# A change to a kernel

A Trainium2 kernel in raw Bass. Each change is traced through the code before it is run; then its result is given, and at the end why.

## The inputs

From the reference program:

~~~python
D_MODEL = 1024
BATCH = 1
SEQ = 1024
DEPTH = 2
N_ATTN_HEADS = 4
QK_NOPE_DIM = 128
QK_ROPE_DIM = 64
QK_HEAD_DIM = QK_NOPE_DIM + QK_ROPE_DIM
V_HEAD_DIM = 128
Q_RANK = 256
KV_RANK = 128
ATTN_WIDTH = N_ATTN_HEADS * V_HEAD_DIM
ROPE_THETA = 10000.0
Q_BLOCK = 128
CONV_CH = 512
CONV_WIDTH = 31
CONV_PAD = CONV_WIDTH // 2
D_MIX = ATTN_WIDTH + CONV_CH
IN_WIDTH = Q_RANK + KV_RANK + QK_ROPE_DIM + 2 * CONV_CH
N_EXPERTS = 16
CAPACITY_FACTOR = 2
EXPERT_FF = 1024
N_MOD = 6
EPS = 1e-6
DEPTH_2 = 1
HG_HEADS = 4
HG_KDIM = 128
HG_VDIM = 128
HG_WIDTH = HG_HEADS * HG_KDIM
CHUNK = 32
LRU_WIDTH = 512
LRU_BLOCKS = 8
LRU_BLOCK_DIM = LRU_WIDTH // LRU_BLOCKS
CONV_WIDTH_2 = 4
LRU_C = 8.0
D_MIX_2 = HG_WIDTH + LRU_WIDTH
D_IN = 4 * HG_WIDTH + 2 * LRU_WIDTH
D_FF = -(-8 * D_MODEL // (3 * 256)) * 256
_drawn_inputs = setup_inputs
def setup_inputs(seed=0):
    out = dict(first_inputs(seed))
    for name, value in second_inputs(seed + 1).items():
        if name != "x":
            out[name + "_2"] = value
    return out
def setup_inputs(seed=0):
    import zlib
    import numpy as np
    out = dict(_drawn_inputs(seed))
    spreads = {}
    factors = {'norm1_g': 4.03,
     'b_ada': 3.274,
     'q_latent_g': 8.0,
     'kv_latent_g': 4.405,
     'q_head_g': 8.0,
     'k_head_g': 8.0,
     'conv_b': 6.992,
     'conv_norm_g': 3.014,
     'conv_norm_b': 8.0,
     'norm2_g': 2.926,
     'mix_norm_w_2': 3.621,
     'hg_norm_w_2': 24.519,
     'lru_ba_2': 47.559,
     'lru_bx_2': 29.464,
     'ffn_norm_w_2': 13.245,
     'final_norm_w_2': 7.475,
     'conv_b_2': 4.688}
    for name, (base, spread) in spreads.items():
        noise = np.random.default_rng([zlib.crc32(name.encode()), seed]).standard_normal(out[name].shape)
        drawn = base * np.exp(spread * noise) if base else spread * noise
        out[name] = __import__('jax').numpy.asarray(drawn.astype(out[name].dtype))
    for name, factor in factors.items():
        out[name] = (out[name] * factor).astype(out[name].dtype)
    return out
~~~

## The kernel

This version passes the check below. Parts that the changes do not touch are left out, as marked.

~~~python
from contextlib import ExitStack, contextmanager
import numpy as np
import concourse.bass as bass
from concourse import mybir
F32 = mybir.dt.float32
F32R = mybir.dt.float32r
I32 = mybir.dt.int32
U32 = mybir.dt.uint32
ALU = mybir.AluOpType
ACT = mybir.ActivationFunctionType
AX = mybir.AxisListType
P = 128
S = 1024
D = 1024
DT = D // P
# ... lines 16 to 51 left out
HG = 4
# ... lines 53 to 87 left out
    def wait(self, n=None):
# ... lines 89 to 92 left out
def build(nc, A, stop=99, depth=DEPTH):
    sem_names = {}
    with ExitStack() as top:
        def sb(name, shape, dt=F32, ctx=top):
            return ctx.enter_context(nc.sbuf_tensor(name, shape, dt))
# ... lines 98 to 129 left out
        sq_sum = sb("sq_sum", [P, S])
# ... lines 131 to 141 left out
        def setup():
            with ExitStack() as ctx:
# ... lines 144 to 161 left out
                zeroed, sq_done, sq_added = sem("su_zeroed"), sem("su_sq_done"), sem("su_sq_added")
                mod_cols = psum[:, 7, 0:DEPTH * N_MOD * DT].rearrange("p (i b j) -> p i b j", b=ADA_BUFS, j=HALF // P)
                with nc.Block() as block:
# ... lines 165 to 185 left out
                    def _(pe):
                        pe.sem_inc(rows_turned, 1)
                        pe.sem_inc(w_used, 4)
# ... lines 189 to 211 left out
                    def _(act):
# ... lines 213 to 223 left out
                        for k in range(DT):
                            if k >= 2:
                                act.wait_ge(sq_added, max(1, k - 2))
                            act.activation(red[:, k % 2, :], x[:, k, :], ACT.Square).then_inc(sq_done, 1)
# ... lines 228 to 237 left out
                    def _(dve):
                        ch = Chain(dve, dve_step)
                        dve.sem_inc(w_lo, 2 * ADA_BUFS)
# ... lines 241 to 263 left out
                        for k in range(1, DT):
                            dve.wait_ge(sq_done, k + 1)
                            if k > 1:
                                dve.wait_ge(sq_added, k - 1)
                            dve.tensor_tensor(sq_sum[:], red[:, 0, :] if k == 1 else sq_sum[:], red[:, k % 2, :],
                                              ALU.add).then_inc(sq_added, 1)
# ... lines 270 to 283 left out
        def norm_tensors(tag, ctx, room=None):
# ... lines 285 to 297 left out
        def norm_pe(pe, t):
            token_sums(pe, psum[:, 0, 0:TB], sq_sum).then_inc(t["summed"], 1)
# ... lines 300 to 308 left out
        def split_tensors(tag, K, ctx):
# ... lines 310 to 312 left out
            for n in ("loaded", "split", "done", "read"):
# ... lines 314 to 320 left out
        def split_tile(eng, w, b, n):
# ... lines 322 to 324 left out
            eng.wait_ge(w["done"][b], used)
# ... lines 326 to 328 left out
        def split_tiles(pool, w, pairs):
            for b in range(2):
                pool.sem_inc(w["split"][b], 1)
# ... lines 332 to 340 left out
        def linear(pe, x_hi, x_lo, K, w, pairs, inputs, between=None):
            for b in range(2):
                pe.sem_inc(w["done"][b], 1)
            for part in range(2):
                if part and between is not None:
                    between()
                for b in range(2):
# ... lines 348 to 354 left out
                    if part:
                        mm.then_inc(w["done"][b], 1)
            with pe.Fori(1, pairs) as i:
                for b in range(2):
# ... lines 359 to 363 left out
                    mm.then_inc(w["done"][b], 1)
        def tile_of(t):
            return lambda n: t[bass.ds(n, 1)].rearrange("a p (k m) -> p (a k) m", m=P)
        def layer(l):
            with ExitStack() as ctx:
# ... lines 369 to 374 left out
                gate = (modl[:, 2, :], modl[:, 5, :])
                with ExitStack() as mixing:
# ... lines 377 to 395 left out
                    if stop > 3:
                        conv_norm_and_mix(l, lc, mix, gate[0])
                if stop > 4:
                    with own_semaphores():
                        experts_part(l, gain, shift[1], gate[1])
        def conv_taps(dve, lc, y, mix, step, done):
            at = [done]
            def more(n):
                for _ in range(n):
                    j, t = divmod(at[0], TAPS_PAD)
                    if t and at[0] > done:
                        dve.wait_ge(step, at[0] - done)
# ... lines 408 to 412 left out
        def project(l, lcols, modl, gain, lc, shift, lat, y, mix):
            with ExitStack() as ctx:
# ... lines 415 to 419 left out
                done, read = w["done"], w["read"]
# ... lines 421 to 423 left out
                with nc.Block() as block:
# ... lines 425 to 439 left out
                    def _(act):
                        act.sem_inc(read[0], 1)
# ... lines 442 to 450 left out
                        with act.Fori(0, CT) as j:
                            act.wait_ge(done[0], j + 2)
                            act.wait_ge(read[1], j + 1)
                            act.activation(sig, banks(0), ACT.Sigmoid).then_inc(read[0], 1)
                        with act.Fori(0, 2) as i:
                            for b in range(2):
                                act.wait_ge(done[b], i + CT + 2)
# ... lines 458 to 460 left out
                    def _(dve):
                        dve.sem_inc(read[1], 1)
# ... lines 463 to 483 left out
                        for j in range(CT):
                            dve.wait_ge(done[1], j + 2)
# ... lines 486 to 494 left out
        def heads(l, lc, lat, q, y, mix):
            q_nope, q_rope, k_nope, k_rope, v = q["q_nope"], q["q_rope"], q["k_nope"], q["k_rope"], q["v"]
            k_hi, k_lo, k_parts = q["k_hi"], q["k_lo"], q["k_parts"]
            with ExitStack() as ctx:
# ... lines 499 to 505 left out
                sq, rot = mix[:, 0:2, :], mix[:, 2, :]
# ... lines 507 to 510 left out
                names = ("w_in", "sq_done", "q_added", "lat_summed", "lat_root", "lat_rstd", "diag_done", "spread_done", "lat_done",
                         "summed", "prod", "raw_done", "v_prod", "v_copied", "row_root", "root_turned", "rstd", "q_scaled",
                         "turned", "sin_part", "cos_part", "roped", "k_done", "k_rounded", "k_split", "rope_split", "conv_step")
                (w_in, sq_done, q_added, lat_summed, lat_rooted, lat_inverted, diag_done, spread_done, lat_done,
# ... lines 515 to 526 left out
                with nc.Block() as block:
# ... lines 528 to 535 left out
                    def _(act):
                        for k in range(4):
# ... lines 538 to 541 left out
                            act.activation(sq[:, k % 2, :], lat[:, k, :], ACT.Square).then_inc(sq_done, 1)
# ... lines 543 to 545 left out
                        for n in range(len(tiles)):
# ... lines 547 to 549 left out
                            act.activation(sq[:, n % 2, :], banks(2 * (n % 2)), ACT.Square).then_inc(sq_done, 1)
# ... lines 551 to 577 left out
                    def _(dve):
# ... lines 579 to 581 left out
                        dve.wait_ge(sq_done, 2)
                        dve.tensor_tensor(sq[:, 0, :], sq[:, 0, :], sq[:, 1, :], ALU.add).then_inc(q_added, 1)
# ... lines 584 to 593 left out
                        dve.wait_ge(sq_done, 4)
# ... lines 595 to 604 left out
                        for n, (kind, j) in enumerate(tiles):
                            dve.wait_ge(sq_done, 5 + n)
# ... lines 607 to 636 left out
                    def _(pe):
                        def head_squares(n, k, first, last):
                            for half in range(2):
                                mm = pe.matmul(psum[0:2 * HEADS, 6 + half, :], sel[:, n, :], sq[:, k, half * HALF:(half + 1) * HALF],
# ... lines 641 to 652 left out
                        token_sums(pe, lat_sums[:, 0:TB], sq[:, 0, :]).then_inc(lat_summed, 1)
                        pe.wait_ge(sq_done, 3)
                        token_sums(pe, lat_sums[:, TB:2 * TB], sq[:, 0, :]).then_inc(lat_summed, 1)
                        pe.wait_ge(sq_done, 4)
# ... lines 657 to 664 left out
                        for n, (kind, j) in enumerate(tiles):
                            if n >= 2:
                                pe.wait_ge(sq_done, 3 + n)
# ... lines 668 to 677 left out
                            if n:
                                pe.wait_ge(sq_done, 4 + n)
                                head_squares(n - 1, (n - 1) % 2, False, False)
                        pe.wait_ge(sq_done, 4 + len(tiles))
# ... lines 682 to 702 left out
        def attend(lc, y, mix, q):
            q_nope, q_rope, v = q["q_nope"], q["q_rope"], q["v"]
            k_hi, k_lo, k_parts = q["k_hi"], q["k_lo"], q["k_parts"]
            with ExitStack() as ctx:
# ... lines 707 to 730 left out
                with nc.Block() as block:
# ... lines 732 to 773 left out
                    def _(pe):
# ... lines 775 to 783 left out
                        for b in range(2):
                            pe.sem_inc(pv_done[b], 1)
# ... lines 786 to 806 left out
                    @block.scalar
                    def _(act):
                        def exps(h, slot, g, blk):
                            act.wait_ge(neg_done, g + 1)
                            act.activation(probs[:, slot, :], score_slot(slot), ACT.Exp, bias=neg_max[:, slot:slot + 1],
                                           scale=q["q_scale"][:, h, blk], accum_out=row_sum[:, slot:slot + 1]).then_inc(exp_done, 1)
                        for b in range(2):
                            act.sem_inc(copied[b], 1)
                            act.sem_inc(out_copied[b], 1)
                        exps(0, 0, 0, slice(0, 1))
                        exps(1, 1, 1, slice(0, 1))
                        with act.Fori(0, TB) as blk:
                            nxt = (blk + 1) % TB
                            for h in range(HEADS):
                                g = HEADS * blk + h
                                slot = h % 2
                                act.wait_ge(pv_done[slot], 2 * blk + h // 2 + 1)
                                for b in range(2):
                                    act.wait_ge(turned[b], g + 1)
                                    act.copy(probs_t[:, slot, b * (TB // 2):(b + 1) * (TB // 2), :],
                                             psum[:, 4 + b, :].rearrange("p (t m) -> p t m", m=P)).then_inc(copied[b], 1)
                                exps((h + 2) % HEADS, slot, g + 2, bass.ds(blk if h < 2 else nxt, 1))
                                act.wait_ge(pv_done[slot], 2 * blk + h // 2 + 2)
                                act.copy(mix[:, h, bass.ds(blk * P, P)], psum[:, 6 + slot, 0:P]).then_inc(out_copied[slot], 1)
                    @block.vector
                    def _(dve):
                        def maxima(h, slot, g, blk):
                            dve.wait_ge(scores_done, g + 1)
                            dve.reduce_max(row_max[:, slot:slot + 1], score_slot(slot), AX.X).then_inc(maxes, 1)
                            dve.wait_ge(maxes, g + 1)
                            dve.tensor_scalar(neg_max[:, slot:slot + 1], row_max[:, slot:slot + 1], q["q_neg"][:, h, blk], None,
                                              ALU.mult).then_inc(neg_done, 1)
                        def normalise(slot, g):
                            dve.wait_ge(exp_done, g + 1)
                            dve.reciprocal(inv_sum[:, slot:slot + 1], row_sum[:, slot:slot + 1]).then_inc(inv_done, 1)
                            dve.wait_ge(inv_done, g + 1)
                            dve.tensor_scalar(probs[:, slot, :], probs[:, slot, :], inv_sum[:, slot:slot + 1], None,
                                              ALU.mult).then_inc(probs_done, 1)
                        def conv_tap(blk, t):
                            if t:
                                dve.wait_ge(conv_step, n_conv * blk + t + 1)
                            tile, tap = (CT - 1, HEADS * blk + t) if t < HEADS else (CT - 2, blk + TAPS_PAD - TB)
                            acc = mix[:, HEADS + tile, :]
                            src = y[:, tile, bass.ds(tap, S)]
                            dve.scalar_tensor_tensor(out=acc, in0=src, scalar=taps[:, t:t + 1], in1=acc,
                                                     op0=ALU.mult, op1=ALU.add).then_inc(conv_step, 1)
                        dve.sem_inc(conv_step, 1)
                        maxima(0, 0, 0, slice(0, 1))
                        maxima(1, 1, 1, slice(0, 1))
                        normalise(0, 0)
                        with dve.Fori(0, TB) as blk:
                            nxt = (blk + 1) % TB
                            dve.wait_ge(taps_in, 2 * blk + 2)
                            dve.wait_ge(conv_step, n_conv * blk + 1)
                            for h in range(HEADS):
                                g = HEADS * blk + h
                                slot = h % 2
                                conv_tap(blk, h)
                                if h == HEADS - 1:
                                    conv_tap(blk, HEADS)
                                normalise(1 - slot, g + 1)
                                maxima((h + 2) % HEADS, slot, g + 2, bass.ds(blk if h < 2 else nxt, 1))
        def conv_norm_and_mix(l, lc, mix, gate):
            with ExitStack() as ctx:
                sq = sb("cn_sq", [P, 2, S], F32, ctx)
                acc = sb("cn_acc", [P, S], F32, ctx)
                stat = sb("cn_stat", [P, 2, TB], F32, ctx)
                diag = sb("cn_diag", [P, TB, P], F32, ctx)
                w = split_tensors("lo", DT, ctx)
                mix_hi, mix_lo = (sb(f"lo_mix_{n}", [P, DT, S], F32R, ctx) for n in ("hi", "lo"))
                names = ("means", "centred", "sq", "added", "var_sum", "root", "rstd", "diag", "spread", "scaled", "silu", "hi", "lo", "sq_done",
                         "sq_added")
                (means, centred, sq_done, added, var_sum, root, rstd, diag_done, spread_done, scaled, silu, hi_done,
                 lo_done, x_sq_done, x_sq_added) = [sem("cn_" + n) for n in names]
                rows = [mix[:, HEADS + j, :] for j in range(CT)]
                mean_banks, spread_banks, var_cols = banks(2), banks(6), psum[:, 2, 0:TB]
                tiles = tile_of(A["w_out"])
                with nc.Block() as block:
                    @block.sync
                    def _(sp):
# ... lines 887 to 893 stand in the diff
                        def variance():
                            pe.wait_ge(added, CT - 1)
                            token_sums(pe, var_cols, acc).then_inc(var_sum, 1)
                            spread(pe, spread_banks, diag, diag_done).then_inc(spread_done, 1)
                        for half in range(2):
                            for j in range(CT):
                                mm = pe.matmul(bank(2 + half), ones, rows[j][:, half * HALF:(half + 1) * HALF],
                                               start=j == 0, stop=j == CT - 1)
                        mm.then_inc(means, 1)
                        linear(pe, mix_hi, mix_lo, DT, w, DT // 2, lo_done, variance)
                    @block.vector
                    def _(dve):
                        def low_part(k):
                            dve.wait_ge(hi_done, k + 1)
                            dve.tensor_tensor(mix_lo[:, k, :], mix[:, k, :], mix_hi[:, k, :].bitcast(F32),
                                              ALU.subtract).then_inc(lo_done, 1)
                        def add(j):
                            dve.wait_ge(sq_done, j + 1)
                            if j > 1:
                                dve.wait_ge(added, j - 1)
                            dve.tensor_tensor(acc[:], sq[:, 0, :] if j == 1 else acc[:], sq[:, j % 2, :], ALU.add).then_inc(added, 1)
                        for b in range(2):
                            dve.sem_inc(w["read"][b], 1)
                        for k in range(HEADS):
                            low_part(k)
                        dve.wait_ge(means, 1)
                        for j in range(CT):
                            dve.scalar_tensor_tensor(out=rows[j], in0=mean_banks, scalar=-1.0 / CONV_CH, in1=rows[j],
                                                     op0=ALU.mult, op1=ALU.add).then_inc(centred, 1)
                            if j >= 2:
                                add(j - 1)
                        add(CT - 1)
                        dve.wait_ge(root, 1)
                        dve.reciprocal(stat[:, 1, :], stat[:, 0, :]).then_inc(rstd, 1)
                        dve.wait_ge(rstd, 1)
                        for b in range(TB):
                            dve.tensor_scalar(diag[:, b, :], ident, stat[:, 1, b:b + 1], None, ALU.mult).then_inc(diag_done, 1)
                        dve.wait_ge(spread_done, 1)
                        for j in range(CT):
                            dve.tensor_tensor(rows[j], rows[j], spread_banks, ALU.mult).then_inc(scaled, 1)
                            if j >= 2:
                                low_part(HEADS + j - 2)
                        for j in (CT - 2, CT - 1):
                            low_part(HEADS + j)
                        add_to_x(dve, w["done"], w["read"], gate, (sq, x_sq_done, x_sq_added))
                    @block.scalar
                    def _(act):
                        for k in range(HEADS):
                            act.copy(mix_hi[:, k, :], mix[:, k, :]).then_inc(hi_done, 1)
                        for j in range(CT):
                            act.wait_ge(centred, j + 1)
                            if j >= 2:
                                act.wait_ge(added, max(1, j - 2))
                            act.activation(sq[:, j % 2, :], rows[j], ACT.Square).then_inc(sq_done, 1)
                        act.wait_ge(var_sum, 1)
                        act.activation(stat[:, 0, :], var_cols, ACT.Sqrt, bias=EPS, scale=1.0 / CONV_CH).then_inc(root, 1)
                        for j in range(CT):
                            act.wait_ge(scaled, j + 1)
                            act.activation(rows[j], rows[j], ACT.Silu, scale=lc("conv_g")[:, j:j + 1],
# ... lines 953 to 959 stand in the diff
                mix_hi, mix_lo = (sb(f"{tag}_mix_{n}", [P, DT, S], F32R, ctx) for n in ("hi", "lo"))
                sq = sb(f"{tag}_sq", [P, 2, S], F32, ctx)
                hi_done, lo_done, x_back, sq_done, sq_added = [sem(f"{tag}_{n}") for n in (
                    "hi_done", "lo_done", "x_back", "sq_done", "sq_added")]
                with nc.Block() as block:
                    @block.sync
                    def _(sp):
                        for b in range(2):
                            sp.dma_start(w["raw"][b][:], tiles(b)).then_inc(w["loaded"][b], 16)
                        sp.wait_ge(lo_done, DT)
                        back(sp).then_inc(x_back, 16)
                        with sp.Fori(1, DT // 2) as i:
                            for b in range(2):
                                sp.wait_ge(w["split"][b], 2 * i + 1)
# ... lines 974 to 986 stand in the diff
                    @block.vector
                    def _(dve):
                        for b in range(2):
                            dve.sem_inc(w["read"][b], 1)
                        for k in range(DT):
                            dve.wait_ge(hi_done, k + 1)
                            dve.tensor_tensor(mix_lo[:, k, :], rows(k), mix_hi[:, k, :].bitcast(F32),
# ... lines 994 to 1006 stand in the diff
                    xn = x[:, bass.ds(2 * i + b, 1), :].rearrange("p a s -> p (a s)")
                    if gate is None:
                        ins = dve.tensor_tensor(xn, banks(4 * b), xn, ALU.add)
                    else:
# ... lines 1011 to 1020 stand in the diff
                slot_gate = sb("slot_gate", [P, EXPERTS], F32, ctx)
                with ExitStack() as running:
                    raw = [sb(f"ex_raw{i}", [P, 4, HALF], F32, running) for i in range(RAW)]
                    hi, lo = ([sb(f"ex_{n}{i}", [P, 4, HALF], F32R, running) for i in range(SPLIT_EARLY)] for n in ("hi", "lo"))
                    loaded = [sem(f"ex_loaded{i}") for i in range(RAW)]
                    w_hi, w_lo = sem("ex_w_hi"), sem("ex_w_lo")
                    pieces = (expert_pieces(l), raw, hi, lo, loaded, w_hi, w_lo)
                    route(l, gain, shift, slots, slot_gate, pieces)
                    if stop > 5:
                        run_experts(slots, slot_gate, pieces)
                if stop > 5:
                    combine(gate)
        def load_ahead(sp, e, j, pieces):
            load_piece, raw, _, _, loaded, _, w_lo = pieces
            split = sp.snap(sp.to_reg(PIECES * e + j + 1))
            sp.wait_ge(w_lo, 1)
            sp.wait_ge(w_lo, split)
            ahead = j + RAW
            load_piece(sp, raw[j % RAW], e + ahead // PIECES, ahead % PIECES).then_inc(loaded[j % RAW], 16)
        def route(l, gain, shift, slots, slot_gate, pieces):
            load_piece, raw, hi, lo, loaded, w_hi, w_lo = pieces
            with ExitStack() as ctx:
                h = sb("rt_h", [P, DT, S], F32, ctx)
                rows = sb("rt_rows", [P, 2, D], F32, ctx)
                t = norm_tensors("n2", ctx, rows[:, 0, :])
                w_r = sb("w_r", [P, DT, EXPERTS], F32, ctx)
                logit = sq_sum[0:EXPERTS, :]
                aff = sb("aff", [P, TB, EXPERTS], F32, ctx)
                stat = sb("rt_stat", [P, 3, TB], F32, ctx)
                assert CAP == P and S // 2 == HALF
                halves = sb("rt_halves", [P, TB // 2, 2, EXPERTS], F32, ctx)
                aff_t = sq_sum[0:2 * EXPERTS, 0:HALF]
                best = sb("best", [2 * EXPERTS, CAP], F32, ctx)
                place = sb("place", [2 * EXPERTS, CAP], U32, ctx)
                place_f = sb("place_f", [2 * EXPERTS, CAP], F32, ctx)
                chosen = sb("chosen", [P, 2, 2, EXPERTS], F32, ctx)
                pick = sb("rt_pick", [P, 3, EXPERTS], F32, ctx)
                part = sb("rt_part", [P, 2, DT, P], F32, ctx)
                names = ("w_in", "scaled", "h_ready", "logits", "logit_copied", "turned", "soft", "exp_done", "aff_done",
                         "aff_turned", "aff_copied", "step", "place_done", "back", "chosen", "flipped", "slots_done", "zeroed", "rows_out")
                (w_in, scaled, h_ready, logits, logit_copied, turned, soft, exp_done, aff_done, aff_turned, aff_copied, step,
                 place_done, back, chosen_done, flipped, slots_done, zeroed, rows_out) = [sem("rt_" + n) for n in names]
                part_in = [sem(f"rt_part_in{b}") for b in range(2)]
                row_turned = [sem(f"rt_row_turned{b}") for b in range(2)]
                row_copied = [sem(f"rt_row_copied{b}") for b in range(2)]
                flip_psum = psum[:, 4, 0:4 * EXPERTS].rearrange("p (a b e) -> p a b e", a=2, b=2)
                soft_psum = psum[:, 4, 0:TB * EXPERTS].rearrange("p (t e) -> p t e", e=EXPERTS)
                with nc.Block() as block:
                    @block.sync
                    def _(sp):
                        sp.dma_start(w_r[:], A["w_router"][bass.ds(l, 1)].rearrange("a (k p) e -> p (a k) e", p=P)).then_inc(w_in, 16)
                        sp.sem_inc(rows_out, 32)
                        with sp.Fori(0, TB) as i:
                            sp.dma_start(moe_rows[bass.ds(i * P, P), :], zero_row[:]).then_inc(zeroed, 16)
                        for j in range(RAW):
                            load_piece(sp, raw[j], 0, j).then_inc(loaded[j], 16)
                        for j in range(SPLIT_EARLY):
                            load_ahead(sp, 0, j, pieces)
                        with sp.Fori(0, TB // 2) as i:
                            for b in range(2):
                                sp.wait_ge(row_copied[b], i + 2)
# ... lines 1082 to 1095 left out
                    def _(act):
                        for b in range(2):
                            act.sem_inc(row_copied[b], 1)
# ... lines 1099 to 1156 left out
                    def _(pe):
                        for b in range(2):
                            pe.sem_inc(row_turned[b], 1)
# ... lines 1160 to 1202 left out
        def run_experts(slots, slot_gate, pieces):
            _, raw, hi, lo, loaded, w_hi, w_lo = pieces
            with ExitStack() as ctx:
# ... lines 1206 to 1226 left out
                with nc.Block() as block:
# ... lines 1228 to 1237 left out
                    def _(pool):
# ... lines 1239 to 1243 left out
                        def scatter(e, count, written, left):
# ... lines 1245 to 1251 left out
                            pool.sem_inc(ye_free, 1)
                        pool.sem_inc(ye_free, 1)
# ... lines 1254 to 1350 left out
                    def _(dve):
# ... lines 1352 to 1361 left out
                            dve.wait_ge(w_used, PIECES * e + 4 * f + 4)
                            dve.tensor_tensor(hid[:, f, :], act_g[:, f, :], bank(2 * f + 1), ALU.mult).then_inc(hid_done, 1)
                        def hidden_lo(e, f):
                            dve.wait_ge(hid_hi_done, 2 * e + f + 1)
                            dve.tensor_tensor(hid_lo[:, four(f), :], in_bank(hid_bank[f]), hid_hi[:, four(f), :].bitcast(F32),
                                              ALU.subtract).then_inc(hid_lo_done, 1)
                        def output(e):
                            dve.wait_ge(w_used, PIECES * e + PIECES)
                            dve.wait_ge(ye_free, e + 1)
                            for o in range(2):
                                dve.tensor_scalar(ye[:, o * HALF:(o + 1) * HALF], bank(6 + o), slot_gate[:, bass.ds(e, 1)], None,
                                                  ALU.mult).then_inc(ye_done, 1)
                        def expert(e, more):
                            for j in range(PARTS, PIECES + PARTS):
                                if j < PIECES or more:
                                    split_lo(e, j)
                                if j == 6:
                                    hidden(e, 0)
                                if j == 8:
                                    hidden_lo(e, 0)
                                if j == 10:
                                    hidden(e, 1)
                                    if more:
                                        rows_lo(e + 1)
                                if j == 12:
                                    hidden_lo(e, 1)
                                if j == 14:
                                    output(e)
                        dve.sem_inc(ye_done, 2)
                        rows_lo(0)
                        for j in range(SPLIT_EARLY, PARTS):
                            split_lo(0, j)
                        with dve.Fori(0, last) as e:
                            expert(e, True)
                        expert(last, False)
        def combine(gate):
            with ExitStack() as ctx:
                rows = [sb(f"cb_rows{b}", [P, TB, 2 * P], F32, ctx) for b in range(2)]
                loaded = [sem(f"cb_loaded{b}") for b in range(2)]
                turned = [sem(f"cb_turned{b}") for b in range(2)]
                read = [sem(f"cb_read{b}") for b in range(2)]
                sq = sb("cb_sq", [P, 2, S], F32, ctx)
                sq_done, sq_added = sem("cb_sq_done"), sem("cb_sq_added")
                with nc.Block() as block:
                    @block.sync
                    def _(sp):
                        for n in range(DT // 2):
                            if n >= 2:
                                sp.wait_ge(turned[1], n)
                            sp.dma_start(rows[n % 2][:], moe_rows[:, 2 * n * P:2 * (n + 1) * P].rearrange(
                                "(t p) m -> p t m", p=P)).then_inc(loaded[n % 2], 16)
                    @block.tensor
                    def _(pe):
                        for j in range(2):
                            pe.sem_inc(turned[j], 1)
                        with pe.Fori(0, DT // 4) as i:
                            for b in range(2):
                                pe.wait_ge(loaded[b], 16 * i + 16)
                                for j in range(2):
                                    pe.wait_ge(read[j], 2 * i + b + 1)
                                    for t in range(TB):
                                        mm = pe.transpose(banks(4 * j)[:, t * P:(t + 1) * P], rows[b][:, t, j * P:(j + 1) * P], ident)
# ... lines 1424 to 1433 stand in the diff
                            dve.sem_inc(read[b], 1)
                        add_to_x(dve, turned, read, gate, (sq, sq_done, sq_added))
        def second(out):
            def s2(name):
                return scols[:, SC[name][0]:SC[name][1]]
            with ExitStack() as ctx:
                mix = sb("mix2", [P, DT, S], F32, ctx)
                with ExitStack() as before:
                    qfg = sb("qfg", [P, 3, HG, S], F32, before)
                    last = sb("hg_last", [P, HG, NCH], F32, before)
                    lru, v, lru_x, kd = x[:, 0:LT, :], x[:, LT:LT + HG, :], mix[:, 0:LT, :], mix[:, LT:LT + HG, :]
                    project2(mix, qfg, lru_x, lru, v, kd, last, s2)
                    if stop > 8:
                        mixers(mix, qfg, lru_x, lru, v, kd, last, s2)
                if stop > 10:
                    mix_out("so", tile_of(A["w_out_2"]), lambda k: mix[:, k, :] if k < HG else lru[:, k - HG, :],
                            lambda sp: sp.dma_start(x[:], x_rows.rearrange("(k p) s -> p k s", p=P)))
            if stop > 11:
                feed_forward(s2("ffn_norm"))
            if stop > 12:
                final_norm(out, s2("final"))
        def scale_rows(dve, dst, gain, done):
            for k in range(DT):
                dve.scalar_tensor_tensor(out=dst[:, k, :], in0=x[:, k, :], scalar=gain[:, k:k + 1], in1=banks(2),
                                         op0=ALU.mult, op1=ALU.mult).then_inc(done, 1)
        def split_norm_act(act, full, hi, scaled, hi_done):
            for k in range(DT):
                act.wait_ge(scaled, k + 1)
                act.copy(hi[:, k, :], full[:, k % 2, :]).then_inc(hi_done, 1)
        def split_norm_dve(dve, full, gain, hi, lo, scaled, hi_done, lo_done):
            def low_part(k):
                dve.wait_ge(hi_done, k + 1)
                dve.tensor_tensor(lo[:, k, :], full[:, k % 2, :], hi[:, k, :].bitcast(F32), ALU.subtract).then_inc(lo_done, 1)
            for k in range(DT):
                if k >= 2:
                    low_part(k - 2)
                    dve.wait_ge(lo_done, k - 1)
                dve.scalar_tensor_tensor(out=full[:, k % 2, :], in0=x[:, k, :], scalar=gain[:, k:k + 1], in1=banks(2),
                                         op0=ALU.mult, op1=ALU.mult).then_inc(scaled, 1)
            low_part(DT - 2)
            low_part(DT - 1)
        def project2(mix, qfg, lru_x, lru_g, v, kd, last, s2):
            q, f, g = (qfg[:, i, :, :] for i in range(3))
            with ExitStack() as ctx:
                xn_hi, xn_lo = (sb("xn_" + n, [P, DT, S], F32R, ctx) for n in ("hi", "lo"))
                t = norm_tensors("n3", ctx, mix[:, 4, :])
                full = mix[:, 0:2, :]
                cum, diff = g[:, 0:2, :], g[:, 2:4, :]
                lb = sb("hg_lb", [P, 3, HG], F32, ctx)
                reset = mix[:, 3, :]
                w = split_tensors("p2", DT, ctx)
                done, read = w["done"], w["read"]
                names = ("scaled", "hi_done", "lo_done", "x_out", "lb", "lb_act", "reset", "keys", "logs", "cums", "grow",
                         "shrink", "diffs", "tail", "q_dec", "k_state", "k_dec")
                (scaled, hi_done, lo_done, x_out, lbs, lb_act, reset_done, keys, logs, cums, grow, shrink, diffs, tail, q_dec,
                 k_state, k_dec) = [sem("p2_" + n) for n in names]
                groups = [(ACT.Sigmoid, f), (ACT.Silu, q), (ACT.Copy, lru_x), (ACT.Copy, v), (ACT.Gelu_apprx_tanh, lru_g), (ACT.Silu, g)]
                n_pairs = len(groups) * HG // 2
                with nc.Block() as block:
                    @block.sync
                    def _(sp):
# ... lines 1495 to 1508 left out
                    def _(act):
                        def take(n):
                            func, dst = groups[n // HG]
                            act.wait_ge(done[n % 2], n // 2 + 2)
# ... lines 1513 to 1521 left out
                        for b in range(2):
                            act.sem_inc(read[b], 1)
# ... lines 1524 to 1585 left out
        def mixers(mix, qfg, lru_x, lru, v, kd, last, s2):
            q, ks, g = (qfg[:, i, :, :] for i in range(3))
            with ExitStack() as ctx:
# ... lines 1589 to 1596 left out
                sq = sb("hc_sq", [P, HG, P], F32, ctx)
# ... lines 1598 to 1622 left out
                with nc.Block() as block:
# ... lines 1624 to 1631 left out
                    def _(pool):
# ... lines 1633 to 1651 left out
                        for done in (scores, ks_turned, v_turned):
                            pool.wait_ge(done, 1)
                        stage(1)
                        with pool.Fori(0, LT) as j:
                            for slot in range(2):
# ... lines 1657 to 1661 left out
                                for done in (scores, ks_turned, v_turned):
                                    pool.wait_ge(done, taken)
# ... lines 1664 to 1681 left out
                    def _(pe):
# ... lines 1683 to 1698 left out
                        for done in (inter, update):
                            pe.sem_inc(done, CPB)
                        for b in range(2):
                            pe.sem_inc(out_turned[b], 1)
# ... lines 1703 to 1747 left out
                    def _(act):
# ... lines 1749 to 1757 left out
                        def outputs(t):
                            act.wait_ge(inter, CPB * t + 2 * CPB)
                            act.copy(v[:, :, block_of(act, t)], heads_of(out_bank)).then_inc(summed, 1)
                            for h in range(HG):
                                act.activation(sq[:, h, :], psum[:, out_bank, h * P:(h + 1) * P], ACT.Square,
# ... lines 1763 to 1765 left out
                        act.sem_inc(out_copied, 1)
# ... lines 1767 to 1791 left out
                    def _(dve):
# ... lines 1793 to 1827 left out
                        dve.sem_inc(state_done, 1)
                        dve.sem_inc(lru_step, 1)
                        for b in range(2):
                            dve.sem_inc(gated[b], 1)
# ... lines 1832 to 1883 left out
        def feed_forward(gain):
# ... lines 1885 to 1887 left out
            with ExitStack() as ctx:
# ... lines 1889 to 1897 left out
                names = ("scaled", "hi_done", "lo_done", "hid_hi_done", "hid_done", "wd_loaded", "wd_split", "sq_done", "sq_added")
                scaled, hi_done, lo_done, hid_hi_done, hid_done, wd_loaded, wd_split, sq_done, sq_added = [sem("ff_" + n) for n in names]
                down_done = [sem(f"ff_down_done{b}") for b in range(2)]
                down_read = [sem(f"ff_down_read{b}") for b in range(2)]
                done, read = w["done"], w["read"]
                gate_banks, up_banks, down_banks = 0, 4, (2, 6)
                with nc.Block() as block:
# ... lines 1905 to 1922 left out
                    def _(pool):
# ... lines 1924 to 1935 left out
                        for b in range(2):
                            pool.sem_inc(w["split"][b], 1)
                        pool.sem_inc(wd_split, 1)
# ... lines 1939 to 1944 left out
                        for j in range(G):
                            pool.wait_ge(done[j], G * groups + 1)
# ... lines 1947 to 1952 left out
                    def _(pe):
                        def first_up():
                            for part in range(2):
                                for b, out in ((0, gate_banks), (1, up_banks)):
# ... lines 1957 to 1963 left out
                                    if part:
                                        mm.then_inc(done[b], 1)
                        def up(g, tiles=range(G)):
                            for j in tiles:
                                for b, out in ((0, gate_banks), (1, up_banks)):
# ... lines 1969 to 1973 left out
                                    mm.then_inc(done[b], 1)
# ... lines 1975 to 1985 left out
                        for b in range(2):
                            pe.sem_inc(done[b], 1)
                        for b in range(2):
                            pe.sem_inc(down_done[b], 2 * per_group)
# ... lines 1990 to 1999 left out
                    def _(act):
                        def gates(g, slot):
                            for j in range(G):
                                n = G * g + j
                                act.wait_ge(done[0], n + 2)
# ... lines 2005 to 2009 left out
                        act.sem_inc(read[0], 1)
# ... lines 2011 to 2015 left out
                        for o in range(DT):
                            act.wait_ge(down_read[o % 2], per_group * (groups - 1) + o // 2 + 2)
                            if o >= 2:
                                act.wait_ge(sq_added, max(1, o - 2))
                            act.activation(full[:, o % 2, :], x[:, o, :], ACT.Square).then_inc(sq_done, 1)
                    @block.vector
                    def _(dve):
                        def hidden(g, slot):
                            for j in range(G):
                                n = G * g + j
                                dve.wait_ge(done[1], n + 2)
# ... lines 2027 to 2031 left out
                        def add_square(o):
                            dve.wait_ge(sq_done, o + 1)
                            if o > 1:
                                dve.wait_ge(sq_added, o - 1)
                            dve.tensor_tensor(sq_sum[:], full[:, 0, :] if o == 1 else sq_sum[:], full[:, o % 2, :],
                                              ALU.add).then_inc(sq_added, 1)
                        def add(g, square=False):
                            for o in range(DT):
# ... lines 2040 to 2042 left out
                                if square and o >= 2:
                                    add_square(o - 1)
                            if square:
                                add_square(DT - 1)
                        dve.sem_inc(read[1], 1)
                        dve.sem_inc(hid_done, 1)
                        for b in range(2):
                            dve.sem_inc(down_read[b], 1)
# ... lines 2051 to 2178 left out
~~~

## The check

Each version is built for the chip and then run in the instruction-level simulator with its race detector on. The run must end, and the outputs must be finite and agree with the reference within bounds. A version can fail by a data race, a semaphore race, a deadlock, NaN or inf, wrong values, a read of memory that it has not written, or a refusal by the build. The simulator fills memory that was never written with NaN and refuses most reads of bytes that still belong to an earlier tile.

## Change 1, to the kernel above

~~~diff
--- before.py
+++ after.py
@@ -887,7 +887,7 @@
                         stream_tiles(sp, lambda n: tiles(n + l * DT), w, DT // 2)
                     @block.gpsimd
                     def _(pool):
-                        pool.memset(sq_sum[:], 0.0).then_inc(x_sq_added, 1)
+                        clear_squares(pool, sq, x_sq_added)
                         split_tiles(pool, w, DT // 2)
                     @block.tensor
                     def _(pe):
@@ -953,7 +953,7 @@
                                            bias=lc("conv_nb")[:, j:j + 1]).then_inc(silu, 1)
                             act.wait_ge(silu, j + 1)
                             act.copy(mix_hi[:, HEADS + j, :], rows[j]).then_inc(hi_done, 1)
-                        square_added(act, w["read"], sq, x_sq_done)
+                        square_added(act, w["read"], sq, x_sq_done, x_sq_added)
         def mix_out(tag, tiles, rows, back):
             with ExitStack() as ctx:
                 w = split_tensors(tag, DT, ctx)
@@ -974,13 +974,13 @@
                                 sp.dma_start(w["raw"][b][:], tiles(2 * i + b)).then_inc(w["loaded"][b], 16)
                     @block.gpsimd
                     def _(pool):
-                        pool.memset(sq_sum[:], 0.0).then_inc(sq_added, 1)
+                        clear_squares(pool, sq, sq_added)
                         split_tiles(pool, w, DT // 2)
                     @block.scalar
                     def _(act):
                         for k in range(DT):
                             act.copy(mix_hi[:, k, :], rows(k)).then_inc(hi_done, 1)
-                        square_added(act, w["read"], sq, sq_done)
+                        square_added(act, w["read"], sq, sq_done, sq_added)
                     @block.tensor
                     def _(pe):
                         linear(pe, mix_hi, mix_lo, DT, w, DT // 2, lo_done)
@@ -994,13 +994,23 @@
                                               ALU.subtract).then_inc(lo_done, 1)
                         dve.wait_ge(x_back, 16)
                         add_to_x(dve, w["done"], w["read"], None, (sq, sq_done, sq_added))
-        def square_added(act, read, sq, sq_done):
+        def clear_squares(pool, sq, sq_added):
+            pool.memset(sq[:, 1, :], 0.0).then_inc(sq_added, 1)
+            pool.memset(sq_sum[:], 0.0).then_inc(sq_added, 1)
+        def square_added(act, read, sq, sq_done, sq_added):
+            act.sem_inc(sq_done, 1)
             with act.Fori(0, DT // 2) as i:
                 for b in range(2):
                     act.wait_ge(read[b], i + 2)
+                    act.wait_ge(sq_added, 2 * i + b + 2)
                     act.activation(sq[:, b, :], x[:, bass.ds(2 * i + b, 1), :].rearrange("p a s -> p (a s)"),
                                    ACT.Square).then_inc(sq_done, 1)
         def add_to_x(dve, done, read, gate, squares):
+            sq, sq_done, sq_added = squares
+            def add_square(n, b):
+                dve.wait_ge(sq_done, n + 1)
+                dve.wait_ge(sq_added, n + 2)
+                dve.tensor_tensor(sq_sum[:], sq_sum[:], sq[:, 1 - b, :], ALU.add).then_inc(sq_added, 1)
             with dve.Fori(0, DT // 2) as i:
                 for b in range(2):
                     dve.wait_ge(done[b], i + 2)
@@ -1011,10 +1021,8 @@
                         ins = dve.scalar_tensor_tensor(out=xn, in0=banks(4 * b), scalar=gate[:, bass.ds(2 * i + b, 1)],
                                                        in1=xn, op0=ALU.mult, op1=ALU.add)
                     ins.then_inc(read[b], 1)
-                    sq, sq_done, sq_added = squares
-                    dve.wait_ge(sq_done, 2 * i + b + 1)
-                    dve.wait_ge(sq_added, 2 * i + b + 1)
-                    dve.tensor_tensor(sq_sum[:], sq_sum[:], sq[:, b, :], ALU.add).then_inc(sq_added, 1)
+                    add_square(2 * i + b, b)
+            add_square(DT, 0)
         def experts_part(l, gain, shift, gate):
             with ExitStack() as ctx:
                 slots = sb("slots", [P, EXPERTS], U32, ctx)
@@ -1424,10 +1432,10 @@
                                     mm.then_inc(turned[j], 1)
                     @block.gpsimd
                     def _(pool):
-                        pool.memset(sq_sum[:], 0.0).then_inc(sq_added, 1)
+                        clear_squares(pool, sq, sq_added)
                     @block.scalar
                     def _(act):
-                        square_added(act, read, sq, sq_done)
+                        square_added(act, read, sq, sq_done, sq_added)
                     @block.vector
                     def _(dve):
                         for b in range(2):
~~~

### Trace

1. The diff, hunk by hunk:
 - `conv_norm_and_mix`, pool: the memset of `sq_sum` becomes `clear_squares(pool, sq, x_sq_added)`. It touches `cn_sq` slot 1 and `sq_sum`.
 - `conv_norm_and_mix`, act: `square_added` also receives `x_sq_added`.
 - `mix_out`, pool and act: the same two edits on `{tag}_sq` and `sq_added`.
 - Helpers: `clear_squares` is new. `square_added` gains a `sem_inc` on `sq_done` and a wait on `sq_added`. `add_to_x` gains `add_square`, which reads slot `1 - b`, plus a trailing `add_square(DT, 0)`.
 - `add_to_x`, old body: the in-place add of slot `b` is replaced by the late add.
 - `combine`, pool and act: the same edits on `cb_sq`.

2. Counts of the new pipeline, with DT = 8. `clear_squares` raises `sq_added` to 1, then 2. `act.sem_inc(sq_done, 1)` gives 1, and square n raises `sq_done` to n + 2. `add_square(n)` waits `sq_done` n + 1 and `sq_added` n + 2, then raises `sq_added` to n + 3.
 - n = 0: `sq_done` 1 comes from the `sem_inc`, `sq_added` 2 from both memsets. It reads slot 1 and leaves `sq_added` at 3.
 - Square 0: waits `read[0]` 2 and `sq_added` 2, writes slot 0, `sq_done` 2.
 - n = 1: waits 2 and 3, reads slot 0, which holds square 0, and leaves 4.
 - n = 4: waits 5 and 6, reads slot 1, which holds square 3, and leaves 7.
 - Final call, n = 8: waits 9 and 10. Square 7 gives `sq_done` 9 and add 7 gives `sq_added` 10. It reads slot 1, holding square 7. All eight squares are summed once.

3. Is a slot overwritten before its reader is done? Square n writes slot n % 2, last read by add n - 1, which reads square n - 2. Add n - 1 leaves `sq_added` at n + 2. `act.wait_ge(sq_added, 2 * i + b + 2)` asks for exactly n + 2. For n = 1 that is 3, after add 0 has read slot 1; for n = 7 it is 9, after add 6. The slot reuse inside the loop is closed.

4. Can the two engines wait on each other? Square n needs `read` for n, issued by DVE before `add_square(n)`, and add n - 1. Add n needs square n - 1. The chain square n-1, add n, square n+1 always points backwards, so no cycle. `read[b]` i + 2 counts one initial `sem_inc` plus i + 1 adds into x; in all three callers that initial increment is printed.

5. Could an increment meet a wait out of order? `sq_added` gets two pool increments first; every DVE increment follows a wait of at least 2. `sq_done` comes from act alone, with its seed before the loop. No competing increment is seen.

6. Operands: `memset` on pool writes SBUF fp32, legal. `add_square` has two SBUF inputs and an SBUF output starting at partition 0, legal. No tensor grows.

7. `mix_out`: is slot 1 of `{tag}_sq` used by anything else in the block? The printed act queue has only the copies to `mix_hi` and `square_added`; DVE uses it only through `add_to_x`. The zero written by pool is what add 0 reads. `combine` is likewise: `cb_sq` has no other user. Both callers are sound.

8. `conv_norm_and_mix`: does `cn_sq` have another user? Yes. The act queue contains `act.activation(sq[:, j % 2, :], rows[j], ACT.Square).then_inc(sq_done, 1)` for j = 0 to 3, so slot 1 is written at j = 1 and j = 3. DVE's `add(j)` reads `sq[:, j % 2, :]`, thus slot 1 for j = 1 and 3. The tuple handed to `add_to_x` is `(sq, x_sq_done, x_sq_added)`, the same tensor. In the old version pool's first instruction touched only `sq_sum`, never this buffer.

9. What orders pool's `memset(sq[:, 1, :])` with the j = 1 square? The memset is the first pool instruction and has no wait in front. The j = 1 square waits `centred` 2 only; its `added` wait applies from j = 2. `centred` comes from DVE after `means` 1 and four `low_part` calls. `means` comes from PE matmuls of `ones` and `rows`, with no wait printed before them. `hi_done` comes from act itself. None of these is raised by pool. Pool's first signal is `x_sq_added`, waited on by act only inside `square_added`, after all the variance squares, and by DVE only in `add_to_x`. `w["split"]` is waited on in `linear`, which PE enters after issuing `means`.

10. So the memset and the j = 1 activation write the same bytes of `cn_sq` slot 1 on two engines with no path between them. DVE's `add(1)` read of slot 1 is equally unordered with the memset. The Trainium skill's architecture page states that engines run in parallel, ordered only through semaphores, so an early finish by pool in practice is no order. The race detector sees this in the first layer that reaches this part.

11. A second effect follows even when pool finishes first: slot 1 then holds the variance square of j = 3 when `add_square(0)` reads it, since nothing clears it again. `sq_sum` would carry that extra term and the next norm would be wrong. That would appear only in values at the end, whereas the unordered access is met earlier, inside the block.

12. Weighing: the counts, slots and both other callers hold. The clear of a shared `cn_sq` in `conv_norm_and_mix` is unordered on every schedule and comes first; the stale term is a later, also certain, fault. The forecast is a data race between pool's memset of slot 1 and act's squares, with DVE's read as a second conflicting access.

Verdict before the run: it fails with a data race (chance of passing: 3 in 100).

### Result

The version failed with a data race.

~~~text
RaceCondition: Single-core race (core 0)
WRITE(cn_sq) without proper synchronization with prior op WRITE(cn_sq) which is Pool instruction #133, but this WRITE is only synchronized with Pool instructions through #132.
Prior Instruction I-2454 :  PL Memset out=[dt.float32@cn_sq_set+1024:[[2048, 128], [1, 1024]]] mode=Const constant=0  update:S[cn_sq_added]++1
Current Instruction I-2873 : ACT Activation wait:S[cn_centred]>=2 out=[dt.float32@cn_sq_set+1024:[[2048, 128], [1, 1024]]] in=[dt.float32@mix_set+5120:[[8192, 128], [1, 1024]], 0, 1, 0] func=ActivationFunctionType.Square  update:S[cn_sq]++1
~~~

## Trying a fix

Steps 9 and 10 found this: I-2454 is pool's memset of `cn_sq` slot 1, Pool #133; I-2873, waiting `cn_centred` 2, is the j = 1 square, synchronized with Pool only through #132. Clearing after `added` 3 also removes step 11's stale term.

~~~diff
--- before.py
+++ after.py
@@ -888,4 +888,5 @@
                     @block.gpsimd
                     def _(pool):
+                        pool.wait_ge(added, CT - 1)
                         clear_squares(pool, sq, x_sq_added)
                         split_tiles(pool, w, DT // 2)
~~~

`added` 3 comes from `add(3)`, which follows all four variance squares and is their last reader, so the memset comes after both engines' use of slot 1 and leaves zeros for `add_square(0)`. The new risk is deadlock, since `split_tiles` now waits too; but `means`, `centred` and `added` are raised without pool's splits. No space or count changes. Left-out lines in the linear loop are the remaining doubt. Chance of passing: 93 in 100.

The patched version passed the check.

The run confirms that the wait on `added` 3 removes the race and causes no deadlock in the simulator; the patched version was not run on a chip. It cures the fault, and the outputs agree with the reference within bounds. It gives up an overlap: Pool's clear of `sq_sum` and its weight splits, which did not need this order, now also start after the variance adds. The `mix_out` and `combine` callers need no such wait.

## Why change 1 failed

The rule is that accesses by two engines to the same bytes, at least one of them a write, need a chain of waits between them; the Trainium skill's architecture page names unsynchronised access to the same memory as a hazard. Before the change, slot 1 passed from variance squares to x squares on ACT, and the wait for `read[1]` put the last variance square and DVE's last variance read in front. Pool stood outside that order.

A chip would be harmed (not run). If the memset ends before the j = 3 square, slot 1 holds the j = 3 variance square when `add_square(0, 0)` reads it, and `sq_sum` is wrong. If it ends between a slot 1 square and DVE's read, it erases a variance term. Only a memset landing after `add(3)` has read would leave both sums right.

The trace in hindsight. Step 9 decided it: it listed the waits before the j = 1 square and found none raised by Pool; step 8 had found the second user of the buffer. Step 12 is false in calling the stale term "also certain": it depends on the memset ending before the j = 3 square, as step 11's "even when pool finishes first" allows; a memset after that square leaves slot 1 zero. The counts of steps 2 and 3 recompute (the final call waits 9 and 10). The patched version keeps these counts and passed, which settles them for the simulator. The `w["split"]` remark in step 9 rested on left-out lines of `linear`.

To carry over. When a helper gains a write to a buffer its callers pass in, check in each caller who else uses that buffer in the same block, whether a wait orders the new write against them, and whether the cleared value survives until its read.
